# A change to a kernel

A Trainium2 kernel in Tile. Each change is traced through the code before it is run; then its result is given, and at the end why.

## The inputs

From the reference program:

~~~python
D_MODEL = 1024
BATCH = 1
SEQ = 1024
DEPTH = 1
CHUNK = 64
LEFT_CHUNKS = 8
BAND = (LEFT_CHUNKS + 1) * CHUNK
Q_BLOCK = 128
EPS = 1e-6
NEG = -1e30
A_HEADS = 8
A_HEAD_DIM = 64
A_WIDTH = A_HEADS * A_HEAD_DIM
REL_CLIP = 128
B_HEADS = 4
B_HEAD_DIM = 64
B_V_DIM = 2 * B_HEAD_DIM
B_QK_WIDTH = B_HEADS * 2 * B_HEAD_DIM
B_WIDTH = B_HEADS * B_V_DIM
T5_BUCKETS = 32
T5_MAX_DIST = 128
N_BRANCH = 2
D_FF = 2816
MIX_IN = 3 * A_WIDTH + 2 * B_QK_WIDTH + B_WIDTH + N_BRANCH * D_MODEL
SPLITS = list(np.cumsum([A_WIDTH, A_WIDTH, A_WIDTH, B_QK_WIDTH, B_QK_WIDTH, B_WIDTH]).tolist())
kernel_name = "hybrid_chunk_band_diff_attn_gated_macaron"
_drawn_inputs = setup_inputs
def setup_inputs(seed: int = 0) -> dict:
    key = jax.random.key(seed)
    ks = jax.random.split(key, 24)
    def dense(k, shape, fan_in):
        return jax.random.normal(k, shape, jnp.float32) * (fan_in ** -0.5)
    def gain(k, shape):
        return 1.0 + 0.05 * jax.random.normal(k, shape, jnp.float32)
    L = DEPTH
    return {
        "x": jax.random.normal(ks[0], (BATCH, SEQ, D_MODEL), jnp.float32),
        "ffn1_norm": gain(ks[1], (L, D_MODEL)),
        "ffn1_w_in": dense(ks[2], (L, D_MODEL, 2 * D_FF), D_MODEL),
        "ffn1_w_out": dense(ks[3], (L, D_FF, D_MODEL), D_FF),
        "mix_norm": gain(ks[4], (L, D_MODEL)),
        "w_mix_in": dense(ks[5], (L, D_MODEL, MIX_IN), D_MODEL),
        "b_gate": 0.02 * jax.random.normal(ks[6], (L, N_BRANCH * D_MODEL), jnp.float32),
        "rel_bias_a": 0.1 * jax.random.normal(ks[7], (L, A_HEADS, 2 * REL_CLIP + 1), jnp.float32),
        "lambda_q1": 0.1 * jax.random.normal(ks[8], (L, B_HEAD_DIM), jnp.float32),
        "lambda_k1": 0.1 * jax.random.normal(ks[9], (L, B_HEAD_DIM), jnp.float32),
        "lambda_q2": 0.1 * jax.random.normal(ks[10], (L, B_HEAD_DIM), jnp.float32),
        "lambda_k2": 0.1 * jax.random.normal(ks[11], (L, B_HEAD_DIM), jnp.float32),
        "subln_g": gain(ks[12], (L, B_V_DIM)),
        "t5_bias": 0.1 * jax.random.normal(ks[13], (B_HEADS, T5_BUCKETS), jnp.float32),
        "w_branch_a": dense(ks[14], (L, A_WIDTH, D_MODEL), A_WIDTH),
        "w_branch_b": dense(ks[15], (L, B_WIDTH, D_MODEL), B_WIDTH),
        "w_o": dense(ks[16], (L, D_MODEL, D_MODEL), D_MODEL),
        "ffn2_norm": gain(ks[17], (L, D_MODEL)),
        "ffn2_w_in": dense(ks[18], (L, D_MODEL, 2 * D_FF), D_MODEL),
        "ffn2_w_out": dense(ks[19], (L, D_FF, D_MODEL), D_FF),
        "final_norm": gain(ks[20], (D_MODEL,)),
    }
def setup_inputs(seed=0):
    import zlib
    import numpy as np
    out = dict(_drawn_inputs(seed))
    spreads = {}
    factors = {'b_gate': 8.0,
     'rel_bias_a': 8.0,
     'lambda_k1': 8.0,
     'lambda_q2': 8.0,
     'subln_g': 3.158,
     't5_bias': 2.675,
     'ffn2_norm': 3.146}
    for name, (base, spread) in spreads.items():
        noise = np.random.default_rng([zlib.crc32(name.encode()), seed]).standard_normal(out[name].shape)
        drawn = base * np.exp(spread * noise) if base else spread * noise
        out[name] = __import__('jax').numpy.asarray(drawn.astype(out[name].dtype))
    for name, factor in factors.items():
        out[name] = (out[name] * factor).astype(out[name].dtype)
    return out
~~~

## The kernel

This version passes the check below.

~~~python
import math
from contextlib import ExitStack
import concourse.bass as bass
import concourse.tile as tile
from concourse import mybir
from concourse.masks import make_identity
from concourse._compat import with_exitstack
F32 = mybir.dt.float32
F32R = mybir.dt.float32r
AF = mybir.ActivationFunctionType
ALU = mybir.AluOpType
PSUM = bass.MemoryType.PSUM
DRAM = bass.MemoryType.DRAM
P = 128
S = 1024
D = 1024
NT = S // P
KT = D // P
HALF = 512
FF = 2816
NF = FF // P
A_HEADS, A_DIM = 8, 64
B_HEADS, B_DIM = 4, 64
REL_CLIP = 128
EPS = 1e-6
BIG = 1e30
LAMBDA_INIT = 0.8 - 0.6 * math.exp(0.0)
QA, KA, VA, QB, KB, VB, GATE = 0, 512, 1024, 1536, 2048, 2560, 3072
T5_RUNS = [
    (-1023, -91, 15), (-90, -64, 14), (-63, -46, 13), (-45, -32, 12),
    (-31, -23, 11), (-22, -16, 10), (-15, -12, 9), (-11, -8, 8),
    (-7, -7, 7), (-6, -6, 6), (-5, -5, 5), (-4, -4, 4), (-3, -3, 3),
    (-2, -2, 2), (-1, -1, 1), (0, 0, 0), (1, 1, 17), (2, 2, 18), (3, 3, 19),
    (4, 4, 20), (5, 5, 21), (6, 6, 22), (7, 7, 23), (8, 11, 24),
    (12, 15, 25), (16, 22, 26), (23, 31, 27), (32, 45, 28), (46, 128, 29),
]
RAW, WU, TF, TT = 6, 20, 8, 3
SPARE = ("T3", "N4", "B22")
WA = 640
EA = 768
WB = 1024
EB = 1152
@with_exitstack
def hybrid_layer_kernel(ctx, tc, x, ffn1_norm, ffn1_w_in, ffn1_w_out, mix_norm, w_mix_in,
                        b_gate, rel_bias_a, lambda_q1, lambda_k1, lambda_q2, lambda_k2,
                        subln_g, t5_bias, w_branch_a, w_branch_b, w_o, ffn2_norm,
                        ffn2_w_in, ffn2_w_out, final_norm, out):
    nc = tc.nc
    x, out = x[0], out[0]
    w_mix = w_mix_in[0]
    const = ctx.enter_context(tc.tile_pool(name="const", bufs=1))
    small = ctx.enter_context(tc.tile_pool(name="small", bufs=4))
    sb = ctx.enter_context(tc.tile_pool(name="sb", bufs=1))
    dram = ctx.enter_context(tc.tile_pool(name="dram", bufs=1, space=DRAM))
    def big(shape, name, dtype=F32R):
        return sb.tile(shape, dtype, tag="big", bufs=14, name=name)
    def raw_tile(shape, name="raw", dtype=F32):
        return sb.tile(shape, dtype, tag="raw", bufs=RAW, name=name)
    def unit(shape, name="unit"):
        return sb.tile(shape, F32R, tag="w", bufs=WU, name=name)
    def temp(shape, name="temp"):
        return sb.tile(shape, F32, tag="f", bufs=TF, name=name)
    def wtemp(shape, name, dtype=F32):
        return sb.tile(shape, dtype, tag="t", bufs=TT, name=name)
    def branch_unit(shape, name):
        return wtemp(shape, name, F32R)
    ident = const.tile([P, P], F32, name="ident")
    make_identity(nc, ident)
    junk = const.tile([P, HALF], mybir.dt.bfloat16, name="junk")
    neg_half = const.tile([P, 1], F32, name="neg_half")
    nc.vector.memset(neg_half, -0.5)
    def split(src, hi, lo, scale=None, on_pool=False):
        if scale is None:
            nc.scalar.copy(out=hi, in_=src)
        else:
            nc.scalar.activation(out=hi, in_=src, func=AF.Copy, scale=scale)
        h = hi.bitcast(F32)
        if scale is None:
            (nc.gpsimd if on_pool else nc.vector).tensor_tensor(out=lo, in0=src, in1=h, op=ALU.subtract)
        else:
            nc.vector.scalar_tensor_tensor(out=lo, in0=src, scalar=scale, in1=h,
                                           op0=ALU.mult, op1=ALU.subtract)
    def split_units(src, make=unit, on_pool=False):
        hi, lo = (make(list(src.shape), n) for n in ("whi", "wlo"))
        split(src, hi, lo, on_pool=on_pool)
        return hi, lo
    def add(out_, a, b, op=ALU.add):
        nc.vector.tensor_tensor(out=out_, in0=a, in1=b, op=op)
    def w_cols(w, c0, n, k0=0, nk=KT):
        return w.rearrange("(k p) f -> p k f", p=P)[:, k0:k0 + nk, c0:c0 + n]
    def load(src, tile_):
        nc.sync.dma_start(out=tile_, in_=src)
        return tile_
    def move(eng, dst, src):
        eng.dma_start(out=dst.bitcast(F32), in_=src.bitcast(F32))
    def mm3(ps, a, b, first, last):
        nc.tensor.matmul(ps, a[0], b[0], start=first, stop=False)
        nc.tensor.matmul(ps, a[0], b[1], start=False, stop=False)
        nc.tensor.matmul(ps, a[1], b[0], start=False, stop=last)
    def load_gain(g):
        t = sb.tile([P, D], F32, tag="gain", bufs=1, name="gain")
        nc.scalar.dma_start(out=t, in_=g.partition_broadcast(P))
        return t
    def rsqrt(v):
        r = small.tile([P, 1], F32, tag="r", name="r")
        nc.gpsimd.tensor_tensor(out=r, in0=v, in1=neg_half, op=ALU.pow)
        return r
    def rstd_row(xt):
        ssq = small.tile([P, 2], F32, tag="ssq", name="ssq")
        for d in range(2):
            nc.scalar.activation(out=junk, in_=xt[:, d * HALF:(d + 1) * HALF], func=AF.Square,
                                 scale=D ** -0.5, accum_out=ssq[:, d:d + 1])
        v = small.tile([P, 1], F32, tag="v", name="v")
        nc.vector.scalar_tensor_tensor(out=v, in0=ssq[:, 0:1], scalar=EPS, in1=ssq[:, 1:2],
                                       op0=ALU.add, op1=ALU.add)
        return rsqrt(v)
    PRODUCTS = (("A11", "B11"), ("A12", "B21"), ("S1", "T1"), ("S2", "T2"),
                ("S3", "T3"), ("S4", "B22"), ("A22", "N4"))
    U_OPS = tuple(a for a, _ in PRODUCTS)
    def new_u():
        return {n: tuple(big([P, 4, HALF], f"{n}{c}") for c in "hl") for n in U_OPS}
    def norm_pair(pr, xt, gain, u, ps, on_vector=False):
        diag = []
        for h in range(2):
            r = rstd_row(xt[h])
            dg = small.tile([P, P], F32, tag="dg", bufs=3, name="dg")
            nc.vector.tensor_scalar(out=dg, in0=ident, scalar1=r, scalar2=None, op0=ALU.mult)
            diag.append(dg)
            for d in range(2):
                c = slice(d * HALF, (d + 1) * HALF)
                (nc.vector if on_vector else nc.gpsimd).tensor_tensor(
                    out=xt[h][:, c], in0=xt[h][:, c], in1=gain[:, c], op=ALU.mult)
        c = slice(pr * P, (pr + 1) * P)
        def block(h, d):
            tr = ps.tile([P, 4, P], F32, tag="tr", bufs=2, name="tr")
            for k in range(4):
                nc.tensor.matmul(tr[:, k, :], xt[h][:, d * HALF + k * P:d * HALF + (k + 1) * P], diag[h],
                                 start=True, stop=True)
            return tr
        def put(name, src, on_pool=False):
            hi, lo = u[name]
            split(src, hi[:, :, c], lo[:, :, c], on_pool=on_pool)
        a21 = temp([P, 4, P], "a21")
        nc.scalar.copy(out=a21, in_=block(1, 0))
        a22 = block(1, 1)
        s1 = temp([P, 4, P], "s1")
        add(s1, a22, a21)
        put("A22", a22)
        a11 = block(0, 0)
        put("A11", a11)
        s2, s3, s4 = (temp([P, 4, P], f"s{n}") for n in (2, 3, 4))
        add(s2, s1, a11, ALU.subtract)
        add(s3, a11, a21, ALU.subtract)
        a12 = block(0, 1)
        put("A12", a12)
        add(s4, a12, s2, ALU.subtract)
        for n, s in (("S1", s1), ("S2", s2), ("S4", s4), ("S3", s3)):
            put(n, s, n in ("S4", "S3"))
    def weight_ops(blocks, shape, on_pool=()):
        t = {}
        def diff(name, a, b):
            t[name] = wtemp(shape, name)
            add(t[name], a, b, ALU.subtract)
            return t[name]
        def get(name):
            if name == "T1":
                diff("T1", blocks["B12"], blocks["B11"])
            elif name == "T2":
                diff("T2", blocks["B22"], t["T1"])
            elif name == "T3":
                diff("T3", blocks["B22"], blocks["B12"])
            elif name == "N4":
                diff("N4", blocks["B21"], t["T2"])
            return split_units(t[name] if name in t else blocks[name], on_pool=name in on_pool)
        return get
    class Combine:
        def __init__(self, ps, shape, sink):
            self.ps, self.shape, self.sink, self.held = ps, shape, sink, {}
        def acc(self):
            n = math.prod(self.shape[1:])
            full = self.ps.tile([P, HALF], F32, tag="mm", bufs=6, name="prod")[:, :n]
            return full if len(self.shape) == 2 else full.rearrange("p (a b) -> p a b", a=self.shape[1])
        def after(self, m, p):
            h = self.held
            if m == 0:
                h["u"] = temp(self.shape, "u")
                nc.scalar.copy(out=h["u"], in_=p)
            elif m == 1:
                c11 = temp(self.shape, "c11")
                add(c11, p, h["u"])
                self.sink(0, 0, c11)
            elif m == 2:
                h["p5"] = p
            elif m == 3:
                add(h["u"], p, h["u"])
                h["c12"] = temp(self.shape, "c12")
                add(h["c12"], h["p5"], h["u"])
            elif m == 4:
                add(h["u"], p, h["u"])
                c22 = temp(self.shape, "c22")
                add(c22, h["p5"], h["u"])
                self.sink(1, 1, c22)
            elif m == 5:
                add(h["c12"], p, h["c12"])
                self.sink(0, 1, h["c12"])
            else:
                add(h["u"], p, h["u"])
                self.sink(1, 0, h["u"])
    def weights(w, c1, c2, on_pool=()):
        r1, r2 = (load(w_cols(w, c, P), raw_tile([P, KT, P])) for c in (c1, c2))
        return weight_ops({"B11": r1[:, :4], "B21": r1[:, 4:], "B12": r2[:, :4], "B22": r2[:, 4:]},
                          [P, 4, P], on_pool)
    def strassen_t(get, u, ps, make_sink, pieces=1):
        n = HALF // pieces
        ops = {}
        for piece in range(pieces):
            c = slice(piece * n, (piece + 1) * n)
            ch = Combine(ps, [P, n], make_sink(piece * n, n))
            for m, (an, bn) in enumerate(PRODUCTS):
                if piece == 0:
                    ops[bn] = get(bn)
                acc = ch.acc()
                for k in range(4):
                    mm3(acc, [v[:, k, :] for v in ops[bn]], [v[:, k, c] for v in u[an]], k == 0, k == 3)
                ch.after(m, acc)
            if piece < pieces - 1:
                yield
    def run_all(gen):
        for _ in gen:
            pass
    def ffn_in(w_in, u, ps, h_d, extra=None):
        silu = []
        for j in range(NF):
            if j == 4 and extra:
                with tc.issue_after(silu[-1].ins):
                    extra(ps)
            def make_sink(c0, n, j=j):
                keep = {}
                def sink(th, blk, ap):
                    if blk == 0:
                        silu.append(nc.scalar.activation(out=ap, in_=ap, func=AF.Silu))
                    keep[th, blk] = ap
                    if (th, 0) in keep and (th, 1) in keep:
                        h = keep[th, 1]
                        nc.vector.tensor_tensor(out=h, in0=h, in1=keep[th, 0], op=ALU.mult)
                        nc.sync.dma_start(out=h_d[j][:, th * HALF + c0:th * HALF + c0 + n], in_=h)
                return sink
            yield from strassen_t(weights(w_in, j * P, FF + j * P, () if j else SPARE),
                                  u, ps, make_sink, 1 if j else 2)
    def ffn_out(w_out, h_d, x_src, x_part, ps, finish):
        xu = [big([P, 2, D], "x", F32) for _ in range(NT // 2)]
        xs = [xu[t // 2][:, t % 2, :] for t in range(NT)]
        for t in range(NT):
            nc.scalar.dma_start(out=xs[t], in_=x_src[t])
        groups = [range(j, j + 2) for j in range(0, NF, 2)]
        for g, js in enumerate(groups):
            last = g == len(groups) - 1
            hs, ws = [], []
            for j in js:
                hr = load(h_d[j], raw_tile([P, S]))
                wr = load(w_out[j * P:(j + 1) * P, :], raw_tile([P, D]))
                hs.append([split_units(hr[:, c * HALF:(c + 1) * HALF]) for c in range(2)])
                ws.append([split_units(wr[:, c * HALF:(c + 1) * HALF]) for c in range(2)])
            for t in ([4, 0, 5, 1, 6, 2, 7, 3] if last else range(NT)):
                xt = xs[t]
                if last and x_part:
                    xt = load(x_part[t], raw_tile([P, D], "xt"))
                tc_ = slice((t % 4) * P, (t % 4 + 1) * P)
                for dh in range(2):
                    c = slice(dh * HALF, (dh + 1) * HALF)
                    po = ps.tile([P, HALF], F32, tag="mm", bufs=6, name="po")
                    for n in range(len(js)):
                        mm3(po, [v[:, tc_] for v in hs[n][t // 4]], ws[n][dh], n == 0, n == len(js) - 1)
                    nc.vector.scalar_tensor_tensor(out=xt[:, c], in0=po, scalar=0.5, in1=xt[:, c],
                                                   op0=ALU.mult, op1=ALU.add)
                if last:
                    finish(t, xt)
                elif x_part and g == len(groups) - 2:
                    nc.sync.dma_start(out=x_part[t], in_=xt)
    def drams(n, shape, name, dtype=F32):
        return [dram.tile(shape, dtype, name=f"{name}{i}") for i in range(n)]
    h_d = drams(NF, [P, S], "h")
    x_part = drams(NT, [P, D], "xp")
    x_mid = drams(NT, [P, D], "xm")
    x_mix = drams(NT, [P, D], "xx")
    q_d = drams(8, [2, P, S], "q", F32R)
    k_d = drams(8, [2, P, S], "k", F32R)
    v_d = drams(2, [S, 2 * HALF], "v", F32R)
    g_d = drams(2 * KT, [P, S], "g")
    ta_d = drams(KT, [P, S], "ta")
    diag_a = dram.tile([A_HEADS, P, EA], F32, name="diag_a")
    diag_b = dram.tile([B_HEADS, P, EB], F32, name="diag_b")
    rows = lambda a: [a[t * P:(t + 1) * P, :] for t in range(NT)]
    gsub = const.tile([P, 1], F32, name="gsub")
    bg = const.tile([P, 16], F32, name="bg")
    neg_lam = const.tile([P, 1], F32, name="neg_lam")
    lams = []
    def skewed(diag, h, length, p0, p1, c0, c1):
        return bass.AP(diag.tensor, diag.offset + h * P * length + P - 1 + p0 * (length - 1) + c0,
                       [[length - 1, p1 - p0], [1, c1 - c0]])
    def setup(ps):
        def stage(shape, name):
            return sb.tile(shape, F32, tag="gain", bufs=1, name=name)
        ea = stage([A_HEADS, EA], "ea")
        n_clip = EA - (2 * REL_CLIP + 1)
        nc.scalar.dma_start(out=ea[:, n_clip:], in_=rel_bias_a[0])
        nc.vector.tensor_scalar(out=ea[:, n_clip:], in0=ea[:, n_clip:], scalar1=-1.0, scalar2=None, op0=ALU.mult)
        nc.vector.tensor_copy(out=ea[:, :n_clip], in_=ea[:, n_clip:n_clip + 1].to_broadcast([A_HEADS, n_clip]))
        nc.scalar.dma_start(out=diag_a, in_=ea.unsqueeze(1).to_broadcast([A_HEADS, P, EA]))
        tb = small.tile([B_HEADS, 32], F32, tag="tb", bufs=1, name="tb")
        nc.scalar.dma_start(out=tb, in_=t5_bias)
        for e0, e1 in ((0, EB - HALF), (EB - HALF, EB)):
            eb = stage([B_HEADS, EB - HALF], "eb")
            for lo, hi, b in T5_RUNS:
                i0, i1 = max(lo + 1023, e0), min(hi + 1024, e1)
                if i0 < i1:
                    nc.vector.tensor_scalar(out=eb[:, i0 - e0:i1 - e0],
                                            in0=tb[:, b:b + 1].to_broadcast([B_HEADS, i1 - i0]),
                                            scalar1=-1.0, scalar2=None, op0=ALU.mult)
            nc.scalar.dma_start(out=diag_b[:, :, e0:e1],
                                in_=eb[:, :e1 - e0].unsqueeze(1).to_broadcast([B_HEADS, P, e1 - e0]))
        far = small.tile([64, 64], F32, tag="far", bufs=1, name="far")
        nc.vector.memset(far, BIG)
        for diag, heads, length, w in ((diag_a, A_HEADS, EA, WA), (diag_b, B_HEADS, EB, WB)):
            for h in range(heads):
                nc.gpsimd.dma_start(out=skewed(diag, h, length, 0, 64, w - 64, w), in_=far)
                if diag is diag_a:
                    nc.gpsimd.dma_start(out=skewed(diag, h, length, 64, P, 0, 64), in_=far)
        for q, k in ((lambda_q1, lambda_k1), (lambda_q2, lambda_k2)):
            qk = []
            for v in (q, k):
                vt = small.tile([P, B_DIM], F32, tag="lv", bufs=2, name="lv")
                nc.scalar.dma_start(out=vt, in_=v[0].partition_broadcast(P))
                qk.append(vt)
            dot = small.tile([P, 1], F32, tag="dot", name="dot")
            nc.vector.tensor_tensor_reduce(out=qk[0], in0=qk[0], in1=qk[1], scale=1.0, scalar=0.0,
                                           op0=ALU.mult, op1=ALU.add, accum_out=dot)
            lams.append(dot)
        nc.scalar.dma_start(out=gsub, in_=subln_g[0].rearrange("(p o) -> p o", o=1))
        nc.vector.tensor_scalar(out=gsub, in0=gsub, scalar1=1.0 - LAMBDA_INIT, scalar2=None, op0=ALU.mult)
        bg_rows = stage([16, P], "bg_rows")
        nc.scalar.dma_start(out=bg_rows, in_=b_gate[0].rearrange("(j p) -> j p", p=P))
        trb = ps.tile([P, 4, P], F32, tag="tr", bufs=2, name="trb")
        nc.tensor.transpose(trb[:, 0, :16], bg_rows, ident[:16, :16])
        nc.vector.tensor_copy(out=bg, in_=trb[:, 0, :16])
    with tc.tile_pool(name="ps1", bufs=1, space=PSUM) as ps:
        u = new_u()
        ffn1 = ffn_in(ffn1_w_in[0], u, ps, h_d, setup)
        for pr in range(4):
            xt = [raw_tile([P, D], "xt") for _ in range(2)]
            for h in range(2):
                load(rows(x)[pr + 4 * h], xt[h])
            if pr == 0:
                gain = load_gain(ffn1_norm[0])
            norm_pair(pr, xt, gain, u, ps, pr == 0)
            if pr == 1:
                next(ffn1)
        run_all(ffn1)
        u2 = {}
        def project_v(br, c0):
            rw = [load(w_cols(w_mix, c0, HALF, 2 * r, 2), raw_tile([P, 2, HALF])) for r in range(4)]
            gets = [weight_ops({"B11": rw[q][:, :, :256], "B12": rw[q][:, :, 256:],
                                "B21": rw[2 + q][:, :, :256], "B22": rw[2 + q][:, :, 256:]},
                               [P, 2, 256]) for q in range(2)]
            def make_sink(a):
                def sink(th, blk, ap):
                    for s in range(2):
                        o = sb.tile([P, HALF], F32R, tag="f", bufs=TF, name="vo")
                        if br == 0:
                            hi = bass.AP(o.tensor, o.offset, [o.ap[0], [256, 2], [192, 2], [1, 64]])
                            lo = bass.AP(o.tensor, o[:, 64:65].offset, [o.ap[0], [256, 2], [64, 2], [1, 64]])
                            src = ap[:, s, :].rearrange("p (a b d) -> p a b d", a=2, b=2)
                        else:
                            hi, lo = (o.rearrange("p (h c d) -> p h c d", h=2, c=2)[:, :, c, :] for c in range(2))
                            src = ap[:, s, :].rearrange("p (h d) -> p h d", h=2)
                        split(src, hi, lo)
                        t = 4 * th + 2 * a + s
                        move(nc.sync, v_d[br][t * P:(t + 1) * P, blk * HALF:(blk + 1) * HALF], o)
                return sink
            ch = [Combine(ps, [P, 2, 256], make_sink(a)) for a in range(2)]
            for ms in ((0, 1, 2), (3, 4), (5, 6)):
                ops = {}
                for a in range(2):
                    for m in ms:
                        an, bn = PRODUCTS[m]
                        if a == 0:
                            ops[m] = [g(bn) for g in gets]
                        acc = ch[a].acc()
                        for s in range(2):
                            c = slice((2 * a + s) * P, (2 * a + s + 1) * P)
                            for k in range(4):
                                mm3(acc[:, s, :], [v[:, k, c] for v in u2[an]],
                                    [v[:, k % 2, :] for v in ops[m][k // 2]], k == 0, k == 3)
                        ch[a].after(m, acc)
        def qk_sink(n):
            def make_sink(c0, w):
                def sink(th, blk, ap):
                    hi = sb.tile([P, w], F32R, tag="f", bufs=TF, name="qkh")
                    lo = ap.bitcast(F32R)
                    split(ap, hi, ap, scale=-0.125 if blk == 0 else None)
                    for c, v in enumerate((hi, lo)):
                        move(nc.sync, (k_d if blk else q_d)[n][c, :, th * HALF + c0:th * HALF + c0 + w], v)
                return sink
            return make_sink
        def gate_sink(j):
            def make_sink(c0, w):
                def sink(th, blk, ap):
                    nc.scalar.activation(out=ap, in_=ap, func=AF.Sigmoid, bias=bg[:, KT * blk + j:KT * blk + j + 1])
                    nc.sync.dma_start(out=g_d[KT * blk + j][:, th * HALF + c0:th * HALF + c0 + w], in_=ap)
                return sink
            return make_sink
        def mixer_in():
            for n in range(8):
                q0, k0 = (QA, KA) if n < 4 else (QB, KB)
                yield from strassen_t(weights(w_mix, q0 + (n % 4) * P, k0 + (n % 4) * P, () if n else SPARE),
                                      u2, ps, qk_sink(n), 1 if n else 2)
                if n < 2:
                    project_v(n, (VA, VB)[n])
            for j in range(KT):
                yield from strassen_t(weights(w_mix, GATE + j * P, GATE + D + j * P), u2, ps, gate_sink(j))
        gain = load_gain(mix_norm[0])
        pair = {}
        def finish1(t, xt):
            if not u2:
                u2.update(new_u())
            nc.sync.dma_start(out=x_mid[t], in_=xt)
            pair[t // 4] = xt
            if t < 4:
                norm_pair(t, [pair[0], pair[1]], gain, u2, ps)
                if t == 3:
                    next(mix)
        mix = mixer_in()
        ffn_out(ffn1_w_out[0], h_d, rows(x), x_part, ps, finish1)
        run_all(mix)
    ys = []
    with tc.tile_pool(name="ps2", bufs=1, space=PSUM) as ps:
        e1, e2 = (small.tile([P, 1], F32, tag="le", bufs=2, name="le") for _ in range(2))
        nc.scalar.activation(out=e1, in_=lams[0], func=AF.Exp)
        nc.scalar.activation(out=e2, in_=lams[1], func=AF.Exp)
        nc.vector.tensor_tensor(out=e2, in0=e2, in1=e1, op=ALU.subtract)
        nc.vector.tensor_scalar(out=neg_lam, in0=e2, scalar1=-LAMBDA_INIT, scalar2=None, op0=ALU.add)
        def load_qkv(n):
            qs, ks = big([P, 2, S], "qs"), big([P, 2, S], "ks")
            for h in range(2):
                for c in range(2):
                    half = slice(64 * (h ^ c), 64 * (h ^ c) + 64)
                    move(nc.sync, qs[half, h, :], q_d[n][c, 64 * h:64 * h + 64, :])
            for c in range(2):
                move(nc.sync, ks[64 * c:64 * c + 64], k_d[n][0].rearrange("(h p) s -> p h s", p=64))
            kl = big([P, 2, S], "kl")
            move(nc.sync, kl[:, 0, :], k_d[n][1])
            vt = big([P, NT, 256], "vt")
            move(nc.sync, vt, v_d[n // 4].rearrange("(t p) c -> p t c", p=P)[:, :, (n % 4) * 256:(n % 4 + 1) * 256])
            return qs, ks, kl, vt
        def scores(qkv, h, i, k0, w):
            qs, ks, kl, _ = qkv
            n = 1 if w <= HALF else 2
            wc = w // n
            sc = ps.tile([P, 2, HALF], F32, tag="sc", bufs=2, name="sc")
            r, c = slice(64 * h, 64 * h + 64), slice(i * P, (i + 1) * P)
            for m in range(n):
                kc = slice(k0 + m * wc, k0 + (m + 1) * wc)
                nc.tensor.matmul(sc[:, m, :wc], qs[:, h, c], ks[:, h, kc], start=True, stop=False)
                nc.tensor.matmul(sc[:, m, :wc], qs[r, h, c], kl[r, 0, kc], start=False, stop=True)
            return sc[:, :n, :wc], n
        def softmax(sc, n, nb, dst, rs):
            mn = small.tile([P, 1], F32, tag="mn", name="mn")
            d3 = dst.rearrange("p (n w) -> p n w", n=n)
            nc.vector.tensor_tensor_reduce(out=d3, in0=sc, in1=nb.rearrange("p (n w) -> p n w", n=n),
                                           scale=1.0, scalar=3e38, op0=ALU.add, op1=ALU.min, accum_out=mn)
            nc.scalar.activation(out=dst, in_=dst, func=AF.Exp, bias=mn, scale=-1.0, accum_out=rs)
        def transpose_p(blocks):
            pt = ps.tile([P, 4, P], F32, tag="pt", bufs=2, name="pt")
            for b, p in enumerate(blocks):
                nc.tensor.transpose(pt[:, b, :], p, ident)
            return split_units(pt[:, :len(blocks), :].rearrange("p b q -> p (b q)"))
        def bias_rows(dst, diag, h, length, w):
            nc.sync.dma_start(out=dst, in_=skewed(diag, h, length, 0, P, 0, w))
        def run(jobs, filler=None):
            live = []
            for step, job in enumerate(list(jobs) + [None] * 4):
                for g in [job] + live[::-1] if job else live[::-1]:
                    next(g, None)
                live = (live + [job] if job else live)[-4:]
        def jobs_a(pr):
            ctx_ = {}
            def job(sb_, h):
                if not ctx_:
                    ctx_["qkv"] = load_qkv(pr)
                    ctx_["y"] = big([P, 2, S], "y")
                    ys.append(ctx_["y"])
                    ctx_["nb"] = big([P, 2, S], "nb", F32)
                    for hh in range(2):
                        bias_rows(ctx_["nb"][:, hh, :WA], diag_a, 2 * pr + hh, EA, WA)
                qkv, y, nb = (ctx_[n] for n in ("qkv", "y", "nb"))
                vt = qkv[3]
                i0, i1 = 2 * sb_, 2 * sb_ + 1
                first = [max(0, i - 4) for i in (i0, i1)]
                slots = [(kb, s) for kb in range(first[1], i0 + 1) for s in range(2)]
                if first[0] < first[1]:
                    slots.append((first[0], 0))
                slots.append((i1, 1))
                pms = []
                for s, i in enumerate((i0, i1)):
                    w = (i - first[s] + 1) * P
                    sc, n = scores(qkv, h, i, first[s] * P, w)
                    pm = raw_tile([P, D], "pm")[:, :w]
                    rs = small.tile([P, 1], F32, tag="rs", name="rs")
                    softmax(sc, n, nb[:, h, WA - w:WA], pm, rs)
                    ri = small.tile([P, 1], F32, tag="ri", name="ri")
                    nc.vector.reciprocal(out=ri, in_=rs)
                    nc.gpsimd.tensor_tensor(out=pm, in0=pm, in1=ri.to_broadcast([P, w]), op=ALU.mult)
                    pms.append(pm)
                yield
                yield
                pts = []
                for u0 in range(0, len(slots), 4):
                    pts.append(transpose_p([pms[s][:, (kb - first[s]) * P:(kb - first[s] + 1) * P]
                                            for kb, s in slots[u0:u0 + 4]]))
                yield
                pv = ps.tile([P, 256], F32, tag="pv", bufs=2, name="pv")
                b = 0
                while b < len(slots):
                    kb, s = slots[b]
                    nq = 2 if b + 1 < len(slots) and slots[b + 1][0] == kb else 1
                    o = (b % 4) * P
                    for c in range(2):
                        nc.tensor.matmul(pv[:, s * P:(s + nq) * P], vt[:, kb, 128 * h:128 * h + 128],
                                         pts[b // 4][c][:, o:o + nq * P], start=(b == 0 and c == 0),
                                         stop=(b + nq == len(slots) and c == 1))
                    b += nq
                if h == 0:
                    ctx_["ysum"] = temp([P, 256], "ysum")
                ysum = ctx_["ysum"]
                rh, rl = slice(64 * h, 64 * h + 64), slice(64 - 64 * h, 128 - 64 * h)
                nc.scalar.copy(out=ysum[rh, :], in_=pv[rl, :])
                nc.vector.tensor_tensor(out=ysum[rh, :], in0=pv[rh, :], in1=ysum[rh, :], op=ALU.add)
                if h == 1:
                    c = slice(sb_ * 256, (sb_ + 1) * 256)
                    split(ysum, y[:, 0, c], y[:, 1, c], on_pool=True)
            return [job(sb_, h) for sb_ in range(4) for h in range(2)]
        def branch_a():
            for jj in range(KT // 2):
                wr = load(w_cols(w_branch_a[0], jj * 256, 256, 0, 4), sb.tile([P, 4, 256], F32, tag="gain", bufs=1, name="wa"))
                for j in (2 * jj, 2 * jj + 1):
                    w = split_units(wr[:, :, (j % 2) * P:(j % 2 + 1) * P], branch_unit)
                    for n in range(2):
                        c = slice(n * HALF, (n + 1) * HALF)
                        gl = load(g_d[j][:, c], temp([P, HALF], "gl"))
                        pb = ps.tile([P, HALF], F32, tag="pv", bufs=2, name="pb")
                        for k in range(4):
                            mm3(pb, [v[:, k, :] for v in w], [ys[k][:, v, c] for v in range(2)], k == 0, k == 3)
                        nc.vector.tensor_tensor(out=gl, in0=pb, in1=gl, op=ALU.mult)
                        nc.sync.dma_start(out=ta_d[j][:, c], in_=gl)
                        yield
        def jobs_b(hb, filler):
            ctx_ = {}
            def job(i):
                if not ctx_:
                    ctx_["qkv"] = load_qkv(4 + hb)
                    ctx_["y"] = big([P, 2, S], "y")
                    ys.append(ctx_["y"])
                    ctx_["nb"] = ctx_["qkv"][2][:, 1, :].bitcast(F32)
                    bias_rows(ctx_["nb"], diag_b, hb, EB, WB)
                qkv, y, nb = (ctx_[n] for n in ("qkv", "y", "nb"))
                vt = qkv[3]
                w = (i + 1) * P
                pr, rs = [], []
                for r in range(2):
                    sc, n = scores(qkv, r, i, 0, w)
                    pm = raw_tile([P, WB], "pm")[:, :w]
                    s_ = small.tile([P, 1], F32, tag="rs", name="rs")
                    softmax(sc, n, nb[:, WB - w:], pm, s_)
                    pr.append(pm)
                    rs.append(s_)
                r1, r2 = (small.tile([P, 1], F32, tag="ri", name="ri") for _ in range(2))
                nc.vector.reciprocal(out=r1, in_=rs[0])
                nc.vector.reciprocal(out=r2, in_=rs[1])
                nc.vector.scalar_tensor_tensor(out=r2, in0=r2, scalar=neg_lam, in1=rs[0],
                                               op0=ALU.mult, op1=ALU.mult)
                nc.vector.scalar_tensor_tensor(out=pr[0], in0=pr[1], scalar=r2, in1=pr[0],
                                               op0=ALU.mult, op1=ALU.add)
                yield
                yield
                pts = []
                for b0 in range(0, i + 1, 4):
                    pts.append(transpose_p([pr[0][:, b * P:(b + 1) * P] for b in range(b0, min(b0 + 4, i + 1))]))
                due[0] += 0.5
                while due[0] >= 1:
                    due[0] -= 1
                    next(filler, None)
                yield
                pv = ps.tile([P, 256], F32, tag="pv", bufs=2, name="pv")
                for kb in range(i + 1):
                    c = slice((kb % 4) * P, (kb % 4 + 1) * P)
                    pt = pts[kb // 4]
                    nc.tensor.matmul(pv, pt[0][:, c], vt[:, kb, :], start=kb == 0, stop=False)
                    nc.tensor.matmul(pv[:, 0:P], pt[1][:, c], vt[:, kb, 0:P], start=False, stop=kb == i)
                o1 = temp([P, P], "o1")
                nc.scalar.activation(out=o1, in_=pv[:, P:], func=AF.Copy, scale=r1)
                o2 = temp([P, P], "o2")
                nc.scalar.activation(out=o2, in_=pv[:, :P], func=AF.Copy, scale=r1)
                nc.gpsimd.tensor_tensor(out=o1, in0=o1, in1=o2, op=ALU.add)
                sq = temp([P, P], "sq")
                v = small.tile([P, 1], F32, tag="v", name="v")
                nc.vector.tensor_tensor_reduce(out=sq, in0=o1, in1=o1, scale=1.0 / P, scalar=EPS,
                                               op0=ALU.mult, op1=ALU.add, accum_out=v)
                dg = small.tile([P, P], F32, tag="dg", bufs=3, name="dg")
                nc.gpsimd.tensor_tensor(out=dg, in0=ident, in1=rsqrt(v).to_broadcast([P, P]), op=ALU.mult)
                yield
                tr = ps.tile([P, 4, P], F32, tag="pt", bufs=2, name="try")
                nc.tensor.matmul(tr[:, 0, :], o1, dg, start=True, stop=True)
                c = slice(i * P, (i + 1) * P)
                split(tr[:, 0, :], y[:, 0, c], y[:, 1, c], scale=gsub)
            return [job(i) for i in range(NT)]
        jobs = []
        for pr in range(4):
            jobs += jobs_a(pr)
        filler = branch_a()
        due = [0]
        for hb in range(4):
            jobs += jobs_b(hb, filler)
        run(jobs)
        for _ in filler:
            pass
    with tc.tile_pool(name="ps3", bufs=1, space=PSUM) as ps:
        def cols(v, g):
            return v.rearrange("p (h c) -> p h c", h=2)[:, :, g * 256:(g + 1) * 256]
        m0 = [big([P, 4, HALF], f"m0{c}") for c in "hlhl"]
        m1 = [big([P, 4, HALF], f"m0{c}") for c in "hlhl"]
        ms = [[], []]
        for jj in range(KT // 2):
            wr = load(w_cols(w_branch_b[0], jj * 256, 256, 0, 4), raw_tile([P, 4, 256]))
            for j in (2 * jj, 2 * jj + 1):
                w = split_units(wr[:, :, (j % 2) * P:(j % 2 + 1) * P], branch_unit)
                for g in range(2):
                    gl = load(cols(g_d[KT + j], g), temp([P, 2, 256], "gl"))
                    ta = load(cols(ta_d[j], g), temp([P, 2, 256], "tA"))
                    pb = ps.tile([P, HALF], F32, tag="mm", bufs=6, name="pb").rearrange("p (h c) -> p h c", h=2)
                    for k in range(4):
                        mm3(pb, [v[:, k, :] for v in w], [cols(ys[4 + k][:, v, :], g) for v in range(2)],
                            k == 0, k == 3)
                    nc.vector.tensor_tensor(out=gl, in0=pb, in1=gl, op=ALU.mult)
                    nc.vector.tensor_tensor(out=gl, in0=gl, in1=ta, op=ALU.add)
                    m = ([m0[2 * (j // 4) + c][:, j % 4, :] for c in range(2)] if g == 0 else
                         [m1[2 * (j // 4) + c][:, j % 4, :] for c in range(2)])
                    split(gl.rearrange("p h c -> p (h c)"), *m)
                    ms[g].append(m)
        gain = load_gain(ffn2_norm[0])
        u3 = {}
        ffn2 = ffn_in(ffn2_w_in[0], u3, ps, h_d)
        for g in range(2):
            toks = [2 * g + 4, 2 * g, 2 * g + 5, 2 * g + 1]
            xt = {t: load(x_mid[t], raw_tile([P, D], "xt")) for t in toks}
            for dh in range(2):
                c = slice(dh * HALF, (dh + 1) * HALF)
                for group in ([toks] if (g, dh) != (1, 1) else [toks[:2], toks[2:]]):
                    po = {t: ps.tile([P, HALF], F32, tag="mm", bufs=6, name="po") for t in group}
                    for k in range(KT):
                        w = split_units(load(w_o[0][k * P:(k + 1) * P, c], wtemp([P, HALF], "wr")))
                        for t in group:
                            n = 2 * (t // 4) + t % 2
                            mm3(po[t], [v[:, n * P:(n + 1) * P] for v in ms[g][k]], w, k == 0, k == KT - 1)
                    for t in group:
                        nc.vector.tensor_tensor(out=xt[t][:, c], in0=po[t], in1=xt[t][:, c], op=ALU.add)
                        if dh == 1:
                            nc.sync.dma_start(out=x_mix[t], in_=xt[t])
                            if t < 4:
                                if not u3:
                                    u3.update(new_u())
                                norm_pair(t, [xt[t], xt[t + 4]], gain, u3, ps)
                                if t == 3:
                                    next(ffn2)
        run_all(ffn2)
        gain_f = load_gain(final_norm)
        def finish2(t, xt):
            o = raw_tile([P, D], "o")
            r = rstd_row(xt)
            for d in range(2):
                c = slice(d * HALF, (d + 1) * HALF)
                nc.vector.scalar_tensor_tensor(out=o[:, c], in0=xt[:, c], scalar=r, in1=gain_f[:, c],
                                               op0=ALU.mult, op1=ALU.mult)
                nc.sync.dma_start(out=out[t * P:(t + 1) * P, c], in_=o[:, c])
        ffn_out(ffn2_w_out[0], h_d, x_mix, None, ps, finish2)
_INS = ['x', 'ffn1_norm', 'ffn1_w_in', 'ffn1_w_out', 'mix_norm', 'w_mix_in', 'b_gate', 'rel_bias_a',
        'lambda_q1', 'lambda_k1', 'lambda_q2', 'lambda_k2', 'subln_g', 't5_bias', 'w_branch_a',
        'w_branch_b', 'w_o', 'ffn2_norm', 'ffn2_w_in', 'ffn2_w_out', 'final_norm']
_OUTS = [((1, S, D), 'float32')]
def kernel(**inputs):
    import numpy as _np
    import concourse.bacc as _bacc
    import concourse.tile as _tile
    from concourse import mybir as _mybir
    from concourse.bass_utils import run_bass_kernel_spmd as _run
    nc = _bacc.Bacc("TRN2", target_bir_lowering=False, num_devices=1)
    arrays, args = {}, []
    for name in _INS:
        a = _np.ascontiguousarray(inputs[name])
        arrays[f"in_{name}_dram"] = a
        args.append(nc.dram_tensor(f"in_{name}_dram", a.shape, _mybir.dt.from_np(a.dtype), kind="ExternalInput").ap())
    for i, (shape, dtype) in enumerate(_OUTS):
        dt = _mybir.dt.from_np(_np.dtype(dtype))
        args.append(nc.dram_tensor(f"out_{i}_dram", shape, dt, kind="ExternalOutput").ap())
    with _tile.TileContext(nc, schedule_with_timeline_sim=True) as tc:
        hybrid_layer_kernel(tc, *args)
    r = _run(nc, [arrays], core_ids=[0])
    got = tuple(r.results[0][f"out_{i}_dram"] for i in range(len(_OUTS)))
    return got[0]
~~~

## The check

Each version is built for the chip and then run in the instruction-level simulator with its race detector on. The run must end, and the outputs must be finite and agree with the reference within bounds. A version can fail by a data race, a semaphore race, a deadlock, NaN or inf, wrong values, a read of memory that it has not written, or a refusal by the build. The simulator fills memory that was never written with NaN and refuses most reads of bytes that still belong to an earlier tile. Tile gives a tile its slot at its first write; tiles of one tag take their slots in the order in which the code first writes them, while other ready work may be reordered; a deadlock over slots is found when the kernel is built. The race detector takes semaphore waits and drains, with what follows from them, as order. Queue order serves between TensorE's matmuls and transposes, except in the row-tile case below; on another engine it does not order a compute instruction's write after an earlier compute instruction's read, whatever the distance. It also counts as data races, when nothing orders them, two engines on one PSUM bank and 32-partition quadrant, reads included; two matmuls from different row tiles of one tiling mode into one bank and quadrant; and two Pool instructions in which different Q7 cores both read or both write the same 16 partitions, the cores being counted from each operand's start partition. A wait on an engine's compute instruction covers its earlier compute instructions. Most reads of SBUF or PSUM bytes last written under another tensor's name are refused, padding included.

## Change 1, to the kernel above

~~~diff
--- before.py
+++ after.py
@@ -295,54 +295,49 @@
     bg = const.tile([P, 16], F32, name="bg")
     neg_lam = const.tile([P, 1], F32, name="neg_lam")
     lams = []
-    def skewed(diag, h, length, p0, p1, c0, c1):
-        return bass.AP(diag.tensor, diag.offset + h * P * length + P - 1 + p0 * (length - 1) + c0,
-                       [[length - 1, p1 - p0], [1, c1 - c0]])
     def setup(ps):
         def stage(shape, name):
             return sb.tile(shape, F32, tag="gain", bufs=1, name=name)
-        ea = stage([A_HEADS, EA], "ea")
-        n_clip = EA - (2 * REL_CLIP + 1)
-        nc.scalar.dma_start(out=ea[:, n_clip:], in_=rel_bias_a[0])
-        nc.vector.tensor_scalar(out=ea[:, n_clip:], in0=ea[:, n_clip:], scalar1=-1.0, scalar2=None, op0=ALU.mult)
-        nc.vector.tensor_copy(out=ea[:, :n_clip], in_=ea[:, n_clip:n_clip + 1].to_broadcast([A_HEADS, n_clip]))
-        nc.scalar.dma_start(out=diag_a, in_=ea.unsqueeze(1).to_broadcast([A_HEADS, P, EA]))
-        tb = small.tile([B_HEADS, 32], F32, tag="tb", bufs=1, name="tb")
-        nc.scalar.dma_start(out=tb, in_=t5_bias)
-        for e0, e1 in ((0, EB - HALF), (EB - HALF, EB)):
-            eb = stage([B_HEADS, EB - HALF], "eb")
-            for lo, hi, b in T5_RUNS:
-                i0, i1 = max(lo + 1023, e0), min(hi + 1024, e1)
-                if i0 < i1:
-                    nc.vector.tensor_scalar(out=eb[:, i0 - e0:i1 - e0],
-                                            in0=tb[:, b:b + 1].to_broadcast([B_HEADS, i1 - i0]),
-                                            scalar1=-1.0, scalar2=None, op0=ALU.mult)
-            nc.scalar.dma_start(out=diag_b[:, :, e0:e1],
-                                in_=eb[:, :e1 - e0].unsqueeze(1).to_broadcast([B_HEADS, P, e1 - e0]))
-        far = small.tile([64, 64], F32, tag="far", bufs=1, name="far")
-        nc.vector.memset(far, BIG)
-        for diag, heads, length, w in ((diag_a, A_HEADS, EA, WA), (diag_b, B_HEADS, EB, WB)):
-            for h in range(heads):
-                nc.gpsimd.dma_start(out=skewed(diag, h, length, 0, 64, w - 64, w), in_=far)
-                if diag is diag_a:
-                    nc.gpsimd.dma_start(out=skewed(diag, h, length, 64, P, 0, 64), in_=far)
+        def negate(dst, src):
+            nc.gpsimd.tensor_scalar(out=dst, in0=src, scalar1=-1.0, scalar2=None, op0=ALU.mult)
         for q, k in ((lambda_q1, lambda_k1), (lambda_q2, lambda_k2)):
             qk = []
             for v in (q, k):
                 vt = small.tile([P, B_DIM], F32, tag="lv", bufs=2, name="lv")
-                nc.scalar.dma_start(out=vt, in_=v[0].partition_broadcast(P))
+                nc.gpsimd.dma_start(out=vt, in_=v[0].partition_broadcast(P))
                 qk.append(vt)
             dot = small.tile([P, 1], F32, tag="dot", name="dot")
             nc.vector.tensor_tensor_reduce(out=qk[0], in0=qk[0], in1=qk[1], scale=1.0, scalar=0.0,
                                            op0=ALU.mult, op1=ALU.add, accum_out=dot)
             lams.append(dot)
-        nc.scalar.dma_start(out=gsub, in_=subln_g[0].rearrange("(p o) -> p o", o=1))
-        nc.vector.tensor_scalar(out=gsub, in0=gsub, scalar1=1.0 - LAMBDA_INIT, scalar2=None, op0=ALU.mult)
+        nc.gpsimd.dma_start(out=gsub, in_=subln_g[0].rearrange("(p o) -> p o", o=1))
+        nc.gpsimd.tensor_scalar(out=gsub, in0=gsub, scalar1=1.0 - LAMBDA_INIT, scalar2=None, op0=ALU.mult)
         bg_rows = stage([16, P], "bg_rows")
-        nc.scalar.dma_start(out=bg_rows, in_=b_gate[0].rearrange("(j p) -> j p", p=P))
+        nc.gpsimd.dma_start(out=bg_rows, in_=b_gate[0].rearrange("(j p) -> j p", p=P))
         trb = ps.tile([P, 4, P], F32, tag="tr", bufs=2, name="trb")
         nc.tensor.transpose(trb[:, 0, :16], bg_rows, ident[:16, :16])
         nc.vector.tensor_copy(out=bg, in_=trb[:, 0, :16])
+        def spread(src, heads, n):
+            return bass.AP(src.tensor, src.offset, [[n, heads], [0, P // heads], [1, n]])
+        def write_rows(diag, heads, length, src, e0, e1):
+            r = P // heads
+            for c in range(heads):
+                nc.gpsimd.dma_start(out=diag[:, c * r:(c + 1) * r, e0:e1], in_=src)
+        ea = stage([P, EA], "ea")
+        n_clip = EA - (2 * REL_CLIP + 1)
+        nc.gpsimd.dma_start(out=ea[:, n_clip:], in_=spread(rel_bias_a[0], A_HEADS, 2 * REL_CLIP + 1))
+        negate(ea[:, n_clip:], ea[:, n_clip:])
+        nc.gpsimd.tensor_copy(out=ea[:, :n_clip], in_=ea[:, n_clip:n_clip + 1].to_broadcast([P, n_clip]))
+        write_rows(diag_a, A_HEADS, EA, ea, 0, EA)
+        tb = small.tile([P, 32], F32, tag="tb", bufs=1, name="tb")
+        nc.gpsimd.dma_start(out=tb, in_=spread(t5_bias, B_HEADS, 32))
+        for e0, e1 in ((0, EB - HALF), (EB - HALF, EB)):
+            eb = stage([P, EB - HALF], "eb")
+            for lo, hi, b in T5_RUNS:
+                i0, i1 = max(lo + 1023, e0), min(hi + 1024, e1)
+                if i0 < i1:
+                    negate(eb[:, i0 - e0:i1 - e0], tb[:, b:b + 1].to_broadcast([P, i1 - i0]))
+            write_rows(diag_b, B_HEADS, EB, eb[:, :e1 - e0], e0, e1)
     with tc.tile_pool(name="ps1", bufs=1, space=PSUM) as ps:
         u = new_u()
         ffn1 = ffn_in(ffn1_w_in[0], u, ps, h_d, setup)
@@ -475,7 +470,11 @@
                 nc.tensor.transpose(pt[:, b, :], p, ident)
             return split_units(pt[:, :len(blocks), :].rearrange("p b q -> p (b q)"))
         def bias_rows(dst, diag, h, length, w):
-            nc.sync.dma_start(out=dst, in_=skewed(diag, h, length, 0, P, 0, w))
+            nc.sync.dma_start(out=dst, in_=bass.AP(diag.tensor, diag.offset + h * P * length + P - 1,
+                                                   [[length - 1, P], [1, w]]))
+            nc.gpsimd.memset(dst[:64, w - 64:], BIG)
+            if diag is diag_a:
+                nc.gpsimd.memset(dst[64:, :64], BIG)
         def run(jobs, filler=None):
             live = []
             for step, job in enumerate(list(jobs) + [None] * 4):
~~~

### Trace

1. The diff, hunk by hunk.
 - `skewed` is removed; its address arithmetic moves inline into `bias_rows`.
 - `setup` is reordered. The lambda loads, `gsub` and `bg_rows` come first, then `ea`, `tb` and the two `eb`. The DMAs move from the scalar queue to the gpsimd queue, and `negate`, the `gsub` scaling and the `ea` fill move from Vector to Pool. `ea`, `tb` and `eb` grow from 8 or 4 partitions to 128. `spread` and `write_rows` are new. The `far` tile and its DMAs are gone.
 - `bias_rows` gains two Pool memsets, on `dst[:64, w - 64:]` and, for branch A, on `dst[64:, :64]`.

2. Does `spread` place the right head on each partition? For A it is `[[257, 8], [0, 16], [1, 257]]` into `ea[:, 511:]`, which is [128, 257]. Flattened, partition 16h+j receives head h. For B it is `[[32, 4], [0, 32], [1, 32]]`, so partition 32h+j receives head h. The element counts agree, 128·257 and 128·32. The ranks differ, 3-D against 2-D. The Trainium skill does not say whether equal counts suffice for the builder, so a small chance of refusal remains open.

3. Does `write_rows` cover every row? For A, r=16 and c=0 writes `diag_a[h, 0:16]` from partitions 16h..16h+15. c=3 writes rows 48..63, and c=7 writes rows 112..127. For B, r=32 and c=0..3 cover 0..127, with column ranges 0..639 and 640..1151. Every row of a head holds the same vector, as the old broadcast gave. The SBUF side takes its partitions from dim 0 with a full-row step, so no later dim steps partitions. Values agree.

4. Are the filled values complete? `n_clip` = 768−257 = 511. `negate` acts in place on columns 511..767, then the copy broadcasts the negated column 511 into 0..510. Both are Pool operations in SBUF on all 128 partitions, with overlapping bytes that Tile orders. For `eb`, the runs cover −1023..128, which is 0..1151 after the shift, so both halves are full. No unwritten bytes reach `diag_b`.

5. Could the `gain` slot deadlock? With `bufs=1`, first writes now come as ffn1 gain, `bg_rows`, `ea`, `eb`, `eb`, mix gain. `setup` runs at `j == 4`, after `run_all(ffn1)` has begun and all four `norm_pair` calls have been emitted. Each tile's readers (transpose, DMA) are emitted before the next tile's first write. `ea` is 3072 bytes per partition against 4096 for the slot. `lv` has two slots and its reduce follows each pair. This closes without a cycle.

6. Does `issue_after` still matter? It binds only instructions on the silu's engine, and `setup` now has none there. Pool work may start earlier, but true dependences still hold: `lams`, `gsub` and `bg` are tracked tiles. Only timing changes.

7. Are the masks numerically the same? The old code put BIG at skewed rows 0..63, columns w−64..w−1, and for A at rows 64..127, columns 0..63. `bias_rows` loads row p from offset P−1+p(length−1), the same address. The memsets then put BIG on the same elements, after the DMA by overlap, and for B through the F32 view of `kl[:, 1, :]`. Values agree.

8. The new Pool memset `nc.gpsimd.memset(dst[64:, :64], BIG)` starts at partition 64. Pool operands in the printed passing code (`pm`, `dg`, `lo`, `r`) start at partition 0. The check counts cores from each operand's start partition, so in this memset core 0 writes partitions 64..79, and core 3 writes 112..127. A full-height Pool instruction writes 64..79 with core 4. Two such writes on the same 16 partitions by different cores count as a race unless ordered. The question is whether anything orders them.

9. First trip, pr=0, sb_=0, h=0. The emitted Pool order is memset M1 on `nb[0:64, 0, 576:640]`, M2 on `nb[64:128, 0, 0:64]`, then M3 and M4 for hh=1, and later `nc.gpsimd.tensor_tensor(out=pm, ...)`. For i=0, w=128, so `softmax` reads `nb[:, 0, 512:640]`. That overlaps M1 and not M2. The chain is M1 → Vector reduce → Exp → reciprocal → Pool multiply. The multiply's wait therefore covers M1 and what preceded it on Pool, not M2, which is emitted after M1. M2 uses core 0 on 64..79, while the multiply uses core 4 on 64..79. Only queue position separates them, unless Tile tracks `nb` more coarsely than by region or the Vector wait lands on a later Pool tick.

10. If tracking were coarser, would the suspicion close? Take pr=1. Its first job is stepped before the older live jobs: `for g in [job] + live[::-1]`. Its memsets wait for the `nb` DMA, which needs only a free `big` slot and `diag_a`. Around them on Pool stand pair 0's `pm` multiplies and `split(ysum, y[:, 0, c], y[:, 1, c], on_pool=True)`, all full-height. That split depends on `pv` of pair 0 and on no byte of pair 1's `nb`, so nothing makes it wait for M2 of pair 1. Pair 0's last `pm` multiply need not precede the memset by a semaphore either. The situation recurs for pr=2 and 3.

11. Does Pool queue order close it? The Trainium skill, on the GPSIMD engine, says consecutive Pool instructions are not a barrier: a core begins the next instruction when its own share is done, and the skill's advice is a wait on the producer's completion semaphore between them. Cores 0 and 4 may thus be in different instructions at once. Tile emits waits from tile access history, and `nb`, `pm` and `y` are different tiles, so no printed line creates the needed wait.

12. Other new Pool neighbours. In `setup`, every Pool compute operand starts at partition 0 with 128 rows, so core k stays on its own 16. M1 and M2 put cores 0..3 on disjoint partitions. Branch B has only the memset starting at 0. The fault is confined to branch A's lower-half memset.

13. Weighing. The masks, addresses, slots and coverage agree with the old version. The rank mismatch in the DMAs could give a build refusal, less likely than the Pool conflict. The core conflict of steps 8 to 11 is met in branch A on ordinary schedules, in four pairs. The forecast is a data race on the write of partitions 64..127 between the memset and a full-height Pool instruction.

Verdict before the run: it fails with a data race (chance of passing: 22 in 100).

### Result

The version passed the check. It also gave the right result on a Trainium2 chip.

## Why change 1 passed

A near version was refused by the build:

~~~text
ValueError: I-9780: neuron-cc cannot compile the DMA traced at kernel.py:467. Its source access pattern on diag_a_162 is [[-1, 128], [1, 640]] ([step, count] in elements, after Bass reshaped it to match the other side), starting at element 127. Dim 0 has a step of -1, and only a later dim may step backwards through DRAM. Issue one DMA for each step of dim 0, or copy in forward order and reorder afterwards (a matmul with a flipped identity reverses the partitions of finite values).
  line 699, in kernel: r = _run(nc, [arrays], core_ids=[0])
~~~

From that version to this one:

~~~diff
--- before.py
+++ after.py
@@ -289,6 +289,6 @@
     g_d = drams(2 * KT, [P, S], "g")
     ta_d = drams(KT, [P, S], "ta")
-    diag_a = dram.tile([A_HEADS, EA], F32, name="diag_a")
-    diag_b = dram.tile([B_HEADS, EB], F32, name="diag_b")
+    diag_a = dram.tile([A_HEADS, P, EA], F32, name="diag_a")
+    diag_b = dram.tile([B_HEADS, P, EB], F32, name="diag_b")
     rows = lambda a: [a[t * P:(t + 1) * P, :] for t in range(NT)]
     gsub = const.tile([P, 1], F32, name="gsub")
@@ -318,19 +318,25 @@
         nc.tensor.transpose(trb[:, 0, :16], bg_rows, ident[:16, :16])
         nc.vector.tensor_copy(out=bg, in_=trb[:, 0, :16])
-        ea = stage([A_HEADS, EA], "ea")
+        def spread(src, heads, n):
+            return bass.AP(src.tensor, src.offset, [[n, heads], [0, P // heads], [1, n]])
+        def write_rows(diag, heads, length, src, e0, e1):
+            r = P // heads
+            for c in range(heads):
+                nc.gpsimd.dma_start(out=diag[:, c * r:(c + 1) * r, e0:e1], in_=src)
+        ea = stage([P, EA], "ea")
         n_clip = EA - (2 * REL_CLIP + 1)
-        nc.gpsimd.dma_start(out=ea[:, n_clip:], in_=rel_bias_a[0])
+        nc.gpsimd.dma_start(out=ea[:, n_clip:], in_=spread(rel_bias_a[0], A_HEADS, 2 * REL_CLIP + 1))
         negate(ea[:, n_clip:], ea[:, n_clip:])
-        nc.gpsimd.tensor_copy(out=ea[:, :n_clip], in_=ea[:, n_clip:n_clip + 1].to_broadcast([A_HEADS, n_clip]))
-        nc.gpsimd.dma_start(out=diag_a, in_=ea)
-        tb = small.tile([B_HEADS, 32], F32, tag="tb", bufs=1, name="tb")
-        nc.gpsimd.dma_start(out=tb, in_=t5_bias)
+        nc.gpsimd.tensor_copy(out=ea[:, :n_clip], in_=ea[:, n_clip:n_clip + 1].to_broadcast([P, n_clip]))
+        write_rows(diag_a, A_HEADS, EA, ea, 0, EA)
+        tb = small.tile([P, 32], F32, tag="tb", bufs=1, name="tb")
+        nc.gpsimd.dma_start(out=tb, in_=spread(t5_bias, B_HEADS, 32))
         for e0, e1 in ((0, EB - HALF), (EB - HALF, EB)):
-            eb = stage([B_HEADS, EB - HALF], "eb")
+            eb = stage([P, EB - HALF], "eb")
             for lo, hi, b in T5_RUNS:
                 i0, i1 = max(lo + 1023, e0), min(hi + 1024, e1)
                 if i0 < i1:
-                    negate(eb[:, i0 - e0:i1 - e0], tb[:, b:b + 1].to_broadcast([B_HEADS, i1 - i0]))
-            nc.gpsimd.dma_start(out=diag_b[:, e0:e1], in_=eb[:, :e1 - e0])
+                    negate(eb[:, i0 - e0:i1 - e0], tb[:, b:b + 1].to_broadcast([P, i1 - i0]))
+            write_rows(diag_b, B_HEADS, EB, eb[:, :e1 - e0], e0, e1)
     with tc.tile_pool(name="ps1", bufs=1, space=PSUM) as ps:
         u = new_u()
@@ -465,6 +471,6 @@
             return split_units(pt[:, :len(blocks), :].rearrange("p b q -> p (b q)"))
         def bias_rows(dst, diag, h, length, w):
-            nc.sync.dma_start(out=dst, in_=bass.AP(diag.tensor, diag.offset + h * length + P - 1,
-                                                   [[-1, P], [1, w]]))
+            nc.sync.dma_start(out=dst, in_=bass.AP(diag.tensor, diag.offset + h * P * length + P - 1,
+                                                   [[length - 1, P], [1, w]]))
             nc.gpsimd.memset(dst[:64, w - 64:], BIG)
             if diag is diag_a:
~~~

The new version keeps the skewed read legal by storing 128 copies of each head's row. In the near version `diag_a` was `[A_HEADS, EA]`, so `bias_rows` stepped back one element per partition with `[[-1, P], [1, w]]`. The build message states the rule: only a later dim may step backwards through DRAM, and dim 0 had step -1.

Here the source is `[[length - 1, P], [1, w]]`. Partition p starts at row p, column 127 - p, so the diagonal shift becomes a forward step of 767 or 1151. Row 0 ends at column 766 of 768 for branch A and 1150 of 1152 for branch B. Row 127 starts at column 0.

The extra rows hold data because `write_rows` covers them: 8 writes of 16 rows, or 4 writes of 32 for each of branch B's two column ranges, and `spread` repeats each head across as many partitions. The message also says that a DMA source is reshaped to match the other side, which fits the 3-D `spread` source.

The Pool memset at partition 64 stands in both versions. The detector accepted it here, so it found enough order; likely Tile's generated semaphores supply it, but which wait does so is not shown.

The trace in hindsight. Step 11 went wrong. It says "no printed line creates the needed wait" and makes a race of that. The core hazard of steps 8 to 10 is real on trn2, but semaphores are never printed in this kernel: Tile generates them all. Step 11 assumed that this covers only overlapping bytes and that Tile ignores the Pool cores. Step 9 had named a way out, "unless Tile tracks `nb` more coarsely than by region", and step 10's "nothing makes it wait for M2 of pair 1" looked only at byte dependences and did not exclude generated waits. The missing explicit wait was therefore no evidence, and the printed code could not turn it into a likely failure.

Step 13 and the last sentence of step 12 inherit the error. Step 2's open rank question is answered by the message's words on reshaping. Step 7 checked the addresses but not whether the direction of dim 0 is legal, the one place where the near version failed; `[[length - 1, P], [1, w]]` is positive. The counts in steps 3 to 5 hold.

To carry over. When a skewed bias is read from DRAM by DMA, check the sign of dim 0's step and that every replicated row the read crosses is written. In a Tile kernel, do not forecast a Pool core race merely because no wait is printed.
